# A change to a kernel

A Trainium2 kernel in Tile for eight cores. Each change is traced through the code before it is run; then its result is given, and at the end why.

## The inputs

From the reference program:

~~~python
D_MODEL = 1024
BATCH = 1
SEQ = 512
DEPTH = 1
CONV_C = 1024
CONV_W = 31
FOX_HEADS = 16
FOX_HD = 64
FOX_W = FOX_HEADS * FOX_HD
Q_BLOCK = 128
IN_SPLITS = (CONV_C, CONV_C, FOX_W, FOX_W, FOX_W, FOX_HEADS, D_MODEL, D_MODEL)
IN_COLS = sum(IN_SPLITS)
PEER_HEADS = 8
PEER_NKEYS = 128
PEER_EXPERTS = PEER_NKEYS * PEER_NKEYS
PEER_DK = 256
PEER_TOPK = 16
PEER_CHUNK = 128
EPS = 1e-6
NEG = -1e30
kernel_name = "hybrid_conv_fox_peer_block"
_drawn_inputs = setup_float32
def setup_float32(seed: int = 0) -> dict:
    key = jax.random.key(0)
    ks = jax.random.split(key, 20)
    f32 = jnp.float32
    D = D_MODEL
    nrm = lambda k, shape, s: jax.random.normal(k, shape, f32) * s
    return {
        "x": nrm(ks[0], (BATCH, SEQ, D), 1.0),
        "norm1_g": 1.0 + nrm(ks[1], (D,), 0.02),
        "w_in": nrm(ks[2], (D, IN_COLS), D ** -0.5),
        "conv_w": nrm(ks[3], (CONV_W, CONV_C), CONV_W ** -0.5),
        "conv_b": nrm(ks[4], (CONV_C,), 0.02),
        "conv_ln_g": 1.0 + nrm(ks[5], (CONV_C,), 0.02),
        "conv_ln_b": nrm(ks[6], (CONV_C,), 0.02),
        "w_conv_out": nrm(ks[7], (CONV_C, D), CONV_C ** -0.5),
        "fox_bf": 1.0 + 4.0 * jax.random.uniform(ks[8], (FOX_HEADS,), f32),
        "w_fox_out": nrm(ks[9], (FOX_W, D), FOX_W ** -0.5),
        "w_out": nrm(ks[10], (D, D), D ** -0.5),
        "norm2_g": 1.0 + nrm(ks[11], (D,), 0.02),
        "peer_wq": nrm(ks[12], (D, PEER_HEADS * PEER_DK), D ** -0.5),
        "peer_k1": nrm(ks[13], (PEER_HEADS, PEER_NKEYS, PEER_DK // 2), (PEER_DK // 2) ** -0.5),
        "peer_k2": nrm(ks[14], (PEER_HEADS, PEER_NKEYS, PEER_DK // 2), (PEER_DK // 2) ** -0.5),
        "peer_u": nrm(ks[15], (PEER_EXPERTS, D), D ** -0.5),
        "peer_v": nrm(ks[16], (PEER_EXPERTS, D), PEER_HEADS ** -0.5),
        "normf_g": 1.0 + nrm(ks[17], (D,), 0.02),
    }
def setup_float32(seed=0):
    import zlib
    import numpy as np
    out = dict(_drawn_inputs(seed))
    spreads = {}
    factors = {'norm1_g': 2.818,
     'conv_ln_g': 11.544,
     'conv_ln_b': 12.207,
     'normf_g': 8.245,
     'conv_b': 5.343,
     'norm2_g': 4.913}
    for name, (base, spread) in spreads.items():
        noise = np.random.default_rng([zlib.crc32(name.encode()), seed]).standard_normal(out[name].shape)
        drawn = base * np.exp(spread * noise) if base else spread * noise
        out[name] = __import__('jax').numpy.asarray(drawn.astype(out[name].dtype))
    for name, factor in factors.items():
        out[name] = (out[name] * factor).astype(out[name].dtype)
    return out
def setup_inputs():
    return {k: jnp.asarray(v).astype(jnp.bfloat16) for k, v in setup_float32(0).items()}
~~~

## The kernel

This version passes the check below. Lines that stand in the diff are not repeated here, as marked.

~~~python
from contextlib import ExitStack
import concourse.bass as bass
import concourse.tile as tile
from concourse import mybir
ALL = ("core_a", "core_b", "hbm")
BF = mybir.dt.bfloat16
F32 = mybir.dt.float32
U32 = mybir.dt.uint32
AF = mybir.ActivationFunctionType
OP = mybir.AluOpType
AX = mybir.AxisListType
def input_shard_spec():
    return {
        "conv_w": (None, ALL),
        "conv_b": (ALL,),
        "fox_bf": (ALL,),
        "peer_wq": (None, ALL),
        "peer_k1": (ALL, None, None),
        "peer_k2": (ALL, None, None),
        "peer_u": (ALL, None),
        "peer_v": (ALL, None),
    }
def bc(ap, shape):
    return ap.to_broadcast(shape)
def kernel(tc, ins, outs):
    nc = tc.nc
    with nc.allow_low_precision(reason="bf16 matmul operands"), ExitStack() as es:
        E = mybir.EngineType
        es.enter_context(tc.manual_schedule(engines={E.PE, E.Activation, E.DVE, E.SP}))
        _body(tc, nc, ins, outs[0], es)
def _body(tc, nc, ins, out, es):
    D, T, P = 1024, 512, 128
# ... lines 33 to 39 stand in the diff
    rcv_g = keep.tile([P, 8, 2, 64], BF, name="rcv_g")
    snd_c = keep.tile([P, 8, 64], BF, name="snd_c")
    rcv_c = keep.tile([P, 8, 64], BF, name="rcv_c")
    snd_o = keep.tile([P, 8, 64], BF, name="snd_o")
    rcv_o = keep.tile([P, 8, 64], BF, name="rcv_o")
    h2T = keep.tile([P, 8, 64], BF, name="h2T")
    h2all = keep.tile([P, 8, 8, 64], BF, name="h2all")
    scr = keep.tile([1, 8, 8], BF, name="scr")
    col = es.enter_context(ExitStack())
    ctx = {}
    ctx["cc"] = col.enter_context(tc.collective(
        replica_groups=group, shared_outs=[rcv_c[:], rcv_g[:], rcv_o[:], h2all[:]], sems=4))
    sem = list(ctx["cc"].sems)
    def send(k, dst, src, **pat):
        inc = ctx["cc"].remote_dma_broadcast_einops(dst[:], src, remote_sem=sem[k], **pat)
        return lambda: ctx["cc"].wait_inc(sem[k], inc, acquire=[dst[:]])
    late = es.enter_context(tc.sbuf_pool(name="late", bufs=1, side="right"))
    prestk = es.enter_context(ExitStack())
    pre = prestk.enter_context(tc.sbuf_pool(name="pre", bufs=1, side="right"))
    mid = es.enter_context(ExitStack())
    mp = mid.enter_context(tc.sbuf_pool(name="mid", bufs=1))
    early = es.enter_context(ExitStack())
    ep = early.enter_context(tc.sbuf_pool(name="early", bufs=1, side="right"))
    nc.scalar.preload_act_table_set("natural_log_exp_and_others")
    xt = [ep.tile([P, D], BF, name=f"xt{i}") for i in range(4)]
    for i in range(4):
        nc.sync.dma_start(out=xt[i][:], in_=x[i * P:(i + 1) * P, :])
    crow = keep.tile([64, P], BF, name="crow")
    for i, nm in enumerate(["norm1_g", "norm2_g", "conv_ln_g", "conv_ln_b"]):
        nc.scalar.dma_start(out=crow[i * 8:(i + 1) * 8, :], in_=ins[nm].rearrange("(k p) -> k p", p=P))
    nc.scalar.dma_start(out=crow[32:63, :], in_=ins["conv_w"][:, :])
    nc.scalar.dma_start(out=crow[63:64, :], in_=ins["conv_b"][:].unsqueeze(0))
    bfb = keep.tile([P, 2], BF, name="bfb")
# ... lines 73 to 96 stand in the diff
    wq = keep.tile([P, 8, 256], BF, name="wq")
    nc.sync.dma_start(out=wq[:], in_=ins["peer_wq"].rearrange("(k p) c -> p k c", p=P))
    kn = keep.tile([P, 2, P], BF, name="kn")
# ... lines 100 to 110 stand in the diff
    warm = keep.tile([P, 512], BF, name="warm")
    nc.vector.memset(warm[:], 0.0)
    ident = keep.tile([P, P], BF, name="ident")
    nc.gpsimd.memset(ident[:], 0.0)
    nc.gpsimd.affine_select(out=ident[:], in_=ident[:], pattern=[[-1, P]], compare_op=OP.not_equal,
# ... lines 116 to 121 stand in the diff
                            fill=0.0, base=0, channel_multiplier=-1)
    cmask = keep.tile([P, P], BF, name="cmask")
    nc.gpsimd.memset(cmask[:], 0.0)
    nc.gpsimd.affine_select(out=cmask[:], in_=cmask[:], pattern=[[-1, P]], compare_op=OP.is_ge,
                            fill=-1e30, base=0, channel_multiplier=1)
    selb = keep.tile([6, 2, P], BF, name="selb")
    sela = keep.tile([6, 2], BF, name="sela")
    nc.vector.tensor_add(sela[:], ident[0:6, 0:2], ident[0:6, 2:4])
    nc.vector.tensor_add(sela[:], sela[:], ident[0:6, 4:6])
    nc.vector.tensor_copy(selb[:], bc(sela[:].unsqueeze(2), [6, 2, P]))
    pair = keep.tile([P, P], F32, name="pair")
    nc.vector.tensor_copy(pair[:, 0:64], ident[:, 0:64])
    nc.vector.tensor_add(pair[:, 0:64], pair[:, 0:64], ident[:, 64:128])
    nc.vector.tensor_copy(pair[:, 64:128], pair[:, 0:64])
    iou = keep.tile([P, P], U32, name="iou")
    nc.gpsimd.iota(iou[:], pattern=[[1, P]], base=0, channel_multiplier=0)
    iota2 = keep.tile([P, P, 2], BF, name="iota2")
    nc.vector.tensor_copy(iota2[:], bc(iou[:].unsqueeze(2), [P, P, 2]))
    M7, M14 = 0xFFFFFF80, 0xFFFFC000
    cst = keep.tile([P, 2], U32, name="cst")
    nc.vector.memset(cst[:, 0:1], M7)
    nc.vector.memset(cst[:, 1:2], M14)
    ps = es.enter_context(tc.psum_pool(name="ps", bufs=1))
    def acc(shape=(P, 512), dt=F32, tag="acc", bufs=4):
        return ps.tile(list(shape), dt, tag=tag, bufs=bufs, name="ps_" + tag)
    def trp(shape, dt=BF):
        return ps.tile(list(shape), dt, tag="tr", bufs=2, name="ps_tr")
    pw = acc()
    for _ in range(8):
        nc.tensor.matmul(pw[:], warm[:, 0:P], warm[:], start=True, stop=True)
    cps = trp([P, 64])
    nc.tensor.transpose(cps[:], crow[:], ident[0:64, 0:64])
    cvec = keep.tile([P, 64], F32, name="cvec")
    nc.vector.tensor_copy(cvec[:], cps[:])
    gs12 = keep.tile([P, 16], F32, name="gs12")
    nc.vector.tensor_scalar(gs12[:], cvec[:, 0:16], 32.0, None, OP.mult)
    lgs = keep.tile([P, 8], F32, name="lgs")
    nc.vector.tensor_scalar(lgs[:], cvec[:, 16:24], 16.0, None, OP.mult)
    lbs = keep.tile([P, 8], F32, name="lbs")
    nc.vector.tensor_scalar(lbs[:], cvec[:, 24:32], 0.5, None, OP.mult)
# ... lines 162 to 174 stand in the diff
        ts = slice(i * P, (i + 1) * P)
# ... lines 176 to 200 stand in the diff
    for b in range(2):
        pv = acc((P, 2, 130))
        for i in range(2):
            for k in range(8):
                nc.tensor.matmul(pv[:, i, :], hT[:, k, (2 * b + i) * P:(2 * b + i + 1) * P], w_v[:, k, :],
                                 start=(k == 0), stop=(k == 7))
        nc.vector.tensor_tensor(fz[:, 2 * b:2 * b + 2, :], pv[:, :, 128:130], bc(bfb[:].unsqueeze(1), [P, 2, 2]), OP.add)
        nc.scalar.copy(vv[:, 2 * b:2 * b + 2, :], pv[:, :, 0:128])
    fn = ep.tile([P, 4, 2], F32, name="fn")
    nc.vector.scalar_tensor_tensor(fn[:], fz[:], -1.0, fz[:], OP.mult, OP.min)
    nc.scalar.activation(fn[:], fn[:], AF.Exp)
    nc.scalar.activation(fn[:], fn[:], AF.Ln, bias=1.0)
    nc.scalar.preload_act_table_set("exp_and_others")
    fl = ep.tile([P, 4, 2], F32, name="fl")
    nc.vector.scalar_tensor_tensor(fl[:], fz[:], 0.0, fn[:], OP.min, OP.subtract)
    def split3(dst, src):
        nc.vector.tensor_copy(dst[:, :, 0, :], src[:])
        nc.vector.tensor_tensor(src[:], src[:], dst[:, :, 0, :], OP.subtract)
        nc.vector.tensor_copy(dst[:, :, 1, :], src[:])
# ... lines 220 to 246 stand in the diff
        qt, hl = 3 - u // 2, u % 2
        N = (qt + 1) * P
        hs = slice(hl * 64, hl * 64 + 64)
        sp = acc()
        nc.tensor.matmul(sp[:, 0:N], qT[hs, qt * P:(qt + 1) * P], kT[hs, 0:N], start=True, stop=False)
        nc.tensor.matmul(sp[:, 0:N], selb[:, hl, :], ncp[:, 0:N], start=False, stop=False)
        nc.tensor.matmul(sp[:, qt * P:N], ident[:], cmask[:], start=False, stop=True)
        nm = ep.tile([P, 1], F32, name="nm", bufs=4)
        nc.vector.tensor_reduce(nm[:], sp[:, 0:N], AX.X, OP.max, negate=True)
        pr = ep.tile([P, T], BF, name="pr", bufs=3)
        rs = ep.tile([P, 1], F32, name="rs", bufs=4)
        nc.scalar.activation(pr[:, 0:N], sp[:, 0:N], AF.Exp, bias=nm[:], accum_out=rs[:])
# ... lines 259 to 268 stand in the diff
            nc.tensor.transpose(pt[:, kt * P:(kt + 1) * P], pr[:, kt * P:(kt + 1) * P], ident[:])
        pts = ep.tile([P, T], BF, name="pts", bufs=2)
        if u % 2:
# ... lines 272 to 306 stand in the diff
        nc.vector.scalar_tensor_tensor(yT[:], ex[:], 1.0, xc[:], OP.add, OP.mult)
        ln["yT"] = yT
    UT = [keep.tile([P, 8, P], BF, name=f"UT{j}") for j in range(16)]
# ... lines 310 to 382 stand in the diff
    for k in range(8):
        for h in range(2):
            nc.tensor.matmul(px[h * 64:(h + 1) * 64, :], mix[:, k, :], wo[:, k, h * 512:(h + 1) * 512],
                             start=(k == 0), stop=(k == 7))
    x2 = late.tile([P, 512], F32, name="x2")
    nc.vector.scalar_tensor_tensor(x2[:], px[:], 0.5, x_own[:], OP.mult, OP.add)
    mid.close()
    vp = es.enter_context(tc.sbuf_pool(name="vp", bufs=1, reuse_waits="tile"))
    V = [vp.tile([P, D], BF, name=f"V{j}") for j in range(16)]
    grcv = [vp.tile([P, 8, 16, 16], BF, name=f"grcv{i}") for i in range(4)]
    junk = pre.tile([P, 512], BF, name="junk")
    ss2 = late.tile([P, 1], F32, name="ss2")
    nc.scalar.activation(junk[:], x2[:], AF.Square, accum_out=ss2[:])
    utr(2)
    pp = acc((P, 1), tag="sm", bufs=1)
    nc.tensor.matmul(pp[:], pair[:], ss2[:], start=True, stop=True)
    utr(3)
    rr = late.tile([P, 1], F32, name="rr")
    nc.scalar.activation(rr[:], pp[:], AF.Ln, bias=deps[:])
    nc.scalar.activation(rr[:], rr[:], AF.Exp, scale=-0.5)
    h2 = pre.tile([P, 512], BF, name="h2")
    nc.vector.tensor_scalar(h2[:], x2[:], rr[:], None, OP.mult)
    pt2 = trp([P, 4, P])
    for j in range(4):
        nc.tensor.transpose(pt2[:, j, :], h2[:, j * P:(j + 1) * P], ident[:])
# ... lines 408 to 415 stand in the diff
    for r in range(1, 8):
        nc.vector.tensor_add(s16[:, 112:128], s16[:, 112:128], ident[:, r * 16:(r + 1) * 16])
    sx = keep.tile([P, 2, 4, 240], BF, name="sx")
    nc.vector.memset(sx[:], 0.0)
    for h in range(2):
        nc.vector.tensor_copy(sx[:, h, :, 112:128], ident[:, h * 64:(h + 1) * 64].rearrange("p (i t) -> p i t", i=4))
    quad = keep.tile([P, 8, 16], F32, name="quad")
    nc.vector.tensor_copy(quad[:], bc(s16[:, 112:128].unsqueeze(1), [P, 8, 16]))
# ... lines 424 to 430 stand in the diff
    prestk.close()
    fin = es.enter_context(tc.sbuf_pool(name="fin", bufs=1, side="right", reuse_waits="tile"))
    rcv_e = fin.tile([P, 3, 64], BF, name="rcv_e")
    prcv = [fin.tile([P, D], BF, name=f"prcv{i}") for i in range(4)]
    orcv = [fin.tile([P, D], BF, name=f"orcv{i}") for i in range(4)]
    aT = fin.tile([P, 16, 4, P], BF, name="aT")
    ctx["cc"] = col.enter_context(tc.collective(
        replica_groups=group, shared_outs=[rcv_e[:], *[t[:] for t in grcv], *[t[:] for t in prcv], *[t[:] for t in orcv]],
        sems=13))
    sem[4:] = list(ctx["cc"].sems)
    qTT = late.tile([P, 2, 512], BF, name="qTT")
    for a in range(2):
        pqq = acc()
        for k in range(8):
# ... lines 445 to 452 stand in the diff
        for i in range(2):
            for a in range(2):
                nc.tensor.matmul(psc[:, i, a, :], qTT[:, a, (2 * b + i) * P:(2 * b + i + 1) * P], kTT[:, a, :],
                                 start=True, stop=True)
        nc.vector.scalar_tensor_tensor(
            sc[:, 2 * b:2 * b + 2].rearrange("p i a n -> p (i a) n").bitcast(U32),
            psc[:].rearrange("p i a n -> p (i a) n").bitcast(U32), cst[:, 0:1],
            bc(iou[:].unsqueeze(1), [P, 4, P]), OP.bitwise_and, OP.bitwise_or)
    v16 = late.tile([P, 4, 2, 16], F32, name="v16")
    sc2 = late.tile([P, 4, 2, P], F32, name="sc2")
    for i in range(4):
        for a in range(2):
            nc.vector.max(v16[:, i, a, 0:8], sc[:, i, a, :])
            nc.vector.match_replace(sc2[:, i, a, :], v16[:, i, a, 0:8], sc[:, i, a, :], -3e38)
            nc.vector.max(v16[:, i, a, 8:16], sc2[:, i, a, :])
    m1 = late.tile([P, 4], F32, name="m1")
    nc.vector.scalar_tensor_tensor(m1[:], v16[:, :, 0, 0], 1.0, v16[:, :, 1, 0], OP.add, OP.add)
    va = late.tile([P, 4, 16], F32, name="va")
    nc.vector.tensor_tensor(va[:], v16[:, :, 0, :], bc(m1[:].unsqueeze(2), [P, 4, 16]), OP.subtract)
    ib = late.tile([P, 4, 2, 16], U32, name="ib")
    nc.vector.tensor_scalar(ib[:, :, 0, :], v16[:, :, 0, :].bitcast(U32), 127, 7, OP.bitwise_and, OP.logical_shift_left)
    nc.vector.tensor_scalar(ib[:, :, 1, :], v16[:, :, 1, :].bitcast(U32), 127, None, OP.bitwise_and)
    NC = 50
    cand = late.tile([P, 4, NC], F32, name="cand")
    cidx = late.tile([P, 4, NC], U32, name="cidx")
    o = 0
    for a0, na, nb in ((0, 1, 16), (1, 1, 8), (2, 1, 5), (3, 1, 4), (4, 1, 3), (5, 3, 2), (8, 8, 1)):
        n = na * nb
        for dst, sa, sb, op in ((cand, va[:], v16[:, :, 1, :], OP.add), (cidx, ib[:, :, 0, :], ib[:, :, 1, :], OP.bitwise_or)):
            d = dst[:, :, o:o + n]
            if na == 1:
                i0, i1 = bc(sa[:, :, a0:a0 + 1], [P, 4, nb]), sb[:, :, 0:nb]
            elif nb == 1:
                i0, i1 = sa[:, :, a0:a0 + na], bc(sb[:, :, 0:1], [P, 4, na])
            else:
                d = d.rearrange("p i (a b) -> p i a b", b=nb)
                i0, i1 = bc(sa[:, :, a0:a0 + na].unsqueeze(3), [P, 4, na, nb]), bc(sb[:, :, 0:nb].unsqueeze(2), [P, 4, na, nb])
            nc.vector.tensor_tensor(d, i0, i1, op)
        o += n
    nc.vector.scalar_tensor_tensor(cand[:].bitcast(U32), cand[:].bitcast(U32), cst[:, 1:2], cidx[:], OP.bitwise_and, OP.bitwise_or)
    c16 = late.tile([P, 4, 16], F32, name="c16")
    cand2 = late.tile([P, 4, NC], F32, name="cand2")
    for i in range(4):
        nc.vector.max(c16[:, i, 0:8], cand[:, i, :])
        nc.vector.match_replace(cand2[:, i, :], c16[:, i, 0:8], cand[:, i, :], -3e38)
        nc.vector.max(c16[:, i, 8:16], cand2[:, i, :])
    ek = late.tile([P, 3, 4, 16], BF, name="ek")
    ei = late.tile([P, 2, 4, 16], U32, name="ei")
    nc.vector.tensor_scalar(ei[:, 0], c16[:].bitcast(U32), 7, 127, OP.logical_shift_right, OP.bitwise_and)
    nc.vector.tensor_scalar(ei[:, 1], c16[:].bitcast(U32), 127, None, OP.bitwise_and)
# ... lines 503 to 514 stand in the diff
            nc.tensor.matmul(pa[:], UT[j][:, k, :], h2all[:, :, k, :], start=(k == 0), stop=(k == 7))
        nc.scalar.activation(aT[:, j].rearrange("p i (r t) -> p i r t", r=8),
                             pa[:].rearrange("p r (i t) -> p i r t", i=4), AF.Gelu_apprx_tanh)
    esnd = late.tile([16, 8, 3, 64], BF, name="esnd")
    def idx_send():
        pe0 = trp([16, 2, T])
        pe1 = trp([16, T])
        for c in range(3):
            for i in range(4):
                d = (pe0[:, c, :] if c < 2 else pe1[:])[:, i * P:(i + 1) * P]
                nc.tensor.transpose(d, ek[:, c, i, :], ident[:])
        for c in range(3):
            s = pe0[:, c, :] if c < 2 else pe1[:]
            nc.vector.tensor_copy(esnd[:, :, c, :], s.rearrange("k (s t) -> k s t", s=8))
        send(4, rcv_e, esnd[:], rearrange="R k S c t -> S (R k) c t")()
    gw = {}
    def onehot(i):
        oa = fin.tile([P, 8, P, 2], BF, name="oa", bufs=2)
        ob = fin.tile([P, 8, P, 2], BF, name="ob", bufs=2)
        shp = [P, 8, P, 2]
        io = bc(iota2[:].unsqueeze(1), shp)
        e = [bc(rcv_e[:, c, i * 16:(i + 1) * 16].rearrange("p (b u) -> p b u", u=2).unsqueeze(2), shp) for c in range(3)]
        nc.vector.tensor_tensor(oa[:], io, e[1], OP.is_equal)
        nc.vector.tensor_tensor(ob[:], io, e[0], OP.is_equal)
        nc.vector.tensor_tensor(ob[:], ob[:], e[2], OP.mult)
        gw[i] = (oa, ob)
    def gmat(i):
        oa, ob = gw[i]
        gsn = fin.tile([P, 8, 16, 16], BF, name="gsn", bufs=2)
        gv = gsn[:].rearrange("p s j t -> p (s j) t")
        for tq in range(4):
            pg = acc((P, 4, P))
            for u in range(4):
                t = tq * 4 + u
                nc.tensor.matmul(pg[:, u, :], oa[:, t // 2, :, t % 2], ob[:, t // 2, :, t % 2], start=True, stop=True)
            nc.scalar.copy(gv[:, :, tq * 4:tq * 4 + 4], pg[:].rearrange("p u e -> p e u"))
        gw[i] = send(5 + i, grcv[i], gsn[:], rearrange="R p S j t -> S p R j t")
    def gmul(i):
        gw[i]()
        av = aT[:, :, i, :].rearrange("p j (r t) -> p j r t", r=8)
        nc.vector.tensor_tensor(av, av, grcv[i][:].rearrange("p r j t -> p j r t"), OP.mult)
    def vtile(i):
        psnd = fin.tile([P, D], BF, name="psnd", bufs=2)
        for h in range(2):
            pv_ = acc()
            for j in range(16):
                nc.tensor.matmul(pv_[:], aT[:, j, i, :], V[j][:, h * 512:(h + 1) * 512], start=(j == 0), stop=(j == 15))
            if h:
                nc.vector.tensor_copy(psnd[:, h * 512:(h + 1) * 512], pv_[:])
            else:
                nc.scalar.copy(psnd[:, h * 512:(h + 1) * 512], pv_[:])
        gw[i] = send(9 + i, prcv[i], psnd[:], rearrange="R (S t) f -> S (R t) f")
    def tail(i):
        py = ps.tile([P, P], F32, tag="po", bufs=1, name="ps_o")
        for q in range(8):
            w = slice(112 - 16 * q, 240 - 16 * q)
            for s in range(2):
                nc.tensor.matmul(py[:], sx[:, q // 4, i, w], x2h[:, s, (q % 4) * P:(q % 4 + 1) * P],
                                 start=(q == 0 and s == 0), stop=False)
        gw[i]()
        for q in range(8):
            nc.tensor.matmul(py[:], s16[:, 112 - 16 * q:240 - 16 * q], prcv[i][:, q * P:(q + 1) * P],
                             start=False, stop=(q == 7))
        jk = late.tile([P, P], BF, name="jk")
        st = late.tile([P, 1], F32, name="st", bufs=2)
        nc.scalar.activation(jk[:], py[:], AF.Square, accum_out=st[:])
        pq_ = acc((P, 1), tag="sm", bufs=1)
        nc.tensor.matmul(pq_[:], quad[:].rearrange("p q m -> p (q m)"), st[:], start=True, stop=True)
        rf = late.tile([P, 1], F32, name="rf", bufs=2)
        nc.scalar.activation(rf[:], pq_[:], AF.Ln, bias=deps[:])
        nc.scalar.activation(rf[:], rf[:], AF.Exp, scale=-0.5)
        osn = fin.tile([P, P], BF, name="osn", bufs=2)
# ... lines 587 to 611 stand in the diff
    vtile(1)
    tail(0)
    gmul(2)
    vtile(2)
    tail(1)
    gmul(3)
    vtile(3)
    tail(2)
    tail(3)
~~~

## The check

Each version is built for the chip and then run in the instruction-level simulator with its race detector on. The run must end, and the outputs must be finite and agree with the reference within bounds. A version can fail by a data race, a semaphore race, a deadlock, NaN or inf, wrong values, a read of memory that it has not written, or a refusal by the build. The simulator fills memory that was never written with NaN and refuses most reads of bytes that still belong to an earlier tile. Tile gives a tile its slot at its first write; tiles of one tag take their slots in the order in which the code first writes them, while other ready work may be reordered; a deadlock over slots is found when the kernel is built.

## Change 1, to the kernel above

~~~diff
--- before.py
+++ after.py
@@ -33,7 +33,6 @@
     EPS = 1e-6
     x = ins["x"].rearrange("b s d -> (b s) d")
     w_in = ins["w_in"]
-    pid = nc.sync.partition_id()
     group = [list(range(8))]
     keep = es.enter_context(tc.sbuf_pool(name="keep", bufs=1))
     snd_g = keep.tile([P, 8, 2, 64], BF, name="snd_g")
@@ -73,24 +72,29 @@
     nc.scalar.dma_start(out=bfb[:], in_=ins["fox_bf"][:].unsqueeze(0).to_broadcast([P, 2]))
     def wcol(t, off, n):
         nc.sync.dma_start(out=t, in_=w_in[:, bass.ds(pid * n + off, n)].rearrange("(k p) c -> p k c", p=P))
+    pid = nc.sync.partition_id()
     wt = {}
-    for nm, off in (("ag", 1024), ("av", 0), ("q", 2048), ("k", 3072)):
+    def wproj(nm, off):
         wt[nm] = ep.tile([P, 8, P], BF, name="w_" + nm)
         wcol(wt[nm][:], off, P)
+    wproj("q", 2048)
+    wproj("k", 3072)
     w_v = ep.tile([P, 8, 130], BF, name="w_v")
+    wcol(w_v[:, :, 128:130], 5120, 2)
     wcol(w_v[:, :, 0:128], 4096, P)
-    wcol(w_v[:, :, 128:130], 5120, 2)
-    for nm, off in (("ga", 5136), ("gb", 6160)):
-        wt[nm] = ep.tile([P, 8, P], BF, name="w_" + nm)
-        wcol(wt[nm][:], off, P)
+    wproj("ag", 1024)
+    wproj("av", 0)
+    wproj("ga", 5136)
+    wproj("gb", 6160)
     wco = mp.tile([P, 8, D], BF, name="wco")
     wfo = mp.tile([P, 8, D], BF, name="wfo")
     wo = mp.tile([P, 8, D], BF, name="wo")
     def big(t, nm):
         for h in range(4):
             nc.sync.dma_start(out=t[:, 2 * h:2 * h + 2, :], in_=ins[nm][h * 256:(h + 1) * 256, :].rearrange("(k p) c -> p k c", p=P))
+    big(wfo, "w_fox_out")
     big(wco, "w_conv_out")
-    big(wfo, "w_fox_out")
+    big(wo, "w_out")
     x_own = keep.tile([P, 512], BF, name="x_own")
     for h in range(2):
         nc.sync.dma_start(out=x_own[h * 64:(h + 1) * 64, :], in_=x[bass.ds(pid * 64, 64), h * 512:(h + 1) * 512])
@@ -100,11 +104,6 @@
     nc.sync.dma_start(out=kn[:, 0], in_=ins["peer_k1"][0])
     nc.sync.dma_start(out=kn[:, 1], in_=ins["peer_k2"][0])
     gf = keep.tile([P, P], BF, name="gf")
-    for h in range(8):
-        nc.sync.dma_start(out=gf[h * 16:(h + 1) * 16, :],
-                          in_=ins["normf_g"][h * P:(h + 1) * P].unsqueeze(0).to_broadcast([16, P]))
-    mhalf = keep.tile([P, 64], F32, name="mhalf")
-    nc.gpsimd.memset(mhalf[:], -0.5)
     DEPS = D * EPS
     deps = keep.tile([P, 1], F32, name="deps")
     nc.vector.memset(deps[:], DEPS)
@@ -116,6 +115,8 @@
                             fill=1.0, base=0, channel_multiplier=1)
     ones = keep.tile([P, P], BF, name="ones")
     nc.vector.memset(ones[:], 1.0)
+    onesf = keep.tile([P, P], F32, name="onesf")
+    nc.vector.memset(onesf[:], 1.0)
     tri = keep.tile([P, 2, P], BF, name="tri")
     nc.gpsimd.memset(tri[:], -1.0)
     nc.gpsimd.affine_select(out=tri[:, 0, :], in_=tri[:, 0, :], pattern=[[1, P]], compare_op=OP.is_ge,
@@ -162,13 +163,18 @@
     hT = ep.tile([P, 8, T], BF, name="hT")
     zc = ep.tile([P, T + 30], BF, name="zc")
     nc.vector.memset(zc[:, 0:30], 0.0)
-    for i in range(4):
-        ss = ep.tile([P, 1], F32, name="ssx", bufs=4)
-        sqx = ep.tile([P, D], BF, name="sqx")
-        nc.scalar.activation(sqx[:], xt[i][:], AF.Square, accum_out=ss[:])
-        nc.scalar.activation(ss[:], ss[:], AF.Ln, bias=deps[:])
-        nc.scalar.activation(ss[:], ss[:], AF.Exp, scale=-0.5)
-        nc.vector.tensor_scalar(xt[i][:], xt[i][:], ss[:], None, OP.mult)
+    ssx = [ep.tile([P, 1], F32, name=f"ssx{i}") for i in range(4)]
+    def xsq(i):
+        sq = ep.tile([P, D], BF, name="sqx", tag="tmp2", bufs=2)
+        if i % 2:
+            nc.vector.scalar_tensor_tensor(sq[:], xt[i][:], 1.0, xt[i][:], OP.mult, OP.mult, accum_out=ssx[i][:])
+        else:
+            nc.scalar.activation(sq[:], xt[i][:], AF.Square, accum_out=ssx[i][:])
+    def xr(i):
+        nc.scalar.activation(ssx[i][:], ssx[i][:], AF.Ln, bias=deps[:])
+        nc.scalar.activation(ssx[i][:], ssx[i][:], AF.Exp, scale=-0.5)
+    def xt_(i):
+        nc.vector.tensor_scalar(xt[i][:], xt[i][:], ssx[i][:], None, OP.mult)
         pt = trp([P, 8, P])
         for k in range(8):
             nc.tensor.transpose(pt[:, k, :], xt[i][:, k * P:(k + 1) * P], ident[:])
@@ -176,25 +182,33 @@
         nc.vector.tensor_tensor(hT[:, 0:5, ts], pt[:, 0:5, :], bc(gs12[:, 0:5].unsqueeze(2), [P, 5, P]), OP.mult)
         for k in range(5, 8):
             nc.scalar.activation(hT[:, k, ts], pt[:, k, :], AF.Copy, scale=gs12[:, k:k + 1])
-    nc.scalar.preload_act_table_set("exp_and_others")
+    xsq(0)
+    xr(0)
+    xsq(1)
+    xr(1)
+    xsq(2)
+    xt_(0)
+    xr(2)
+    xsq(3)
+    xt_(1)
+    xr(3)
+    xt_(2)
+    xt_(3)
     dg = ep.tile([P, 31, P], BF, name="dg")
     for k in range(31):
         nc.gpsimd.tensor_scalar(dg[:, k, :], ident[:], cvec[:, 32 + k:33 + k], 0.5, OP.mult, OP.mult)
-    def proj(w):
-        p_ = acc()
-        for k in range(8):
-            nc.tensor.matmul(p_[:], w[:, k, :], hT[:, k, :], start=(k == 0), stop=(k == 7))
+    def proj(w, p_=None, c=slice(0, T), dep=None):
+        p_ = p_ or acc()
+        for k in range(8):
+            nc.tensor.matmul(p_[:, c], w[:, k, :], hT[:, k, c], start=(k == 0), stop=(k == 7))
         return p_
-    pag = proj(wt["ag"])
-    tg = ep.tile([P, T], F32, name="tg")
-    nc.scalar.activation(tg[:], pag[:], AF.Tanh, scale=0.5)
-    pav = proj(wt["av"])
-    nc.vector.scalar_tensor_tensor(zc[:, 30:], tg[:], 1.0, pav[:], OP.add, OP.mult)
     qT = ep.tile([P, T], BF, name="qT")
     kT = ep.tile([P, T], BF, name="kT")
-    pq = proj(wt["q"])
+    pq = proj(wt["q"], c=slice(0, 256))
+    pk = proj(wt["k"], c=slice(0, 256))
+    proj(wt["q"], pq, c=slice(256, 512))
     nc.scalar.activation(qT[:], pq[:], AF.Copy, scale=0.125)
-    pk = proj(wt["k"])
+    proj(wt["k"], pk, c=slice(256, 512))
     nc.vector.tensor_copy(kT[:], pk[:])
     vv = ep.tile([P, 4, P], BF, name="vv")
     fz = ep.tile([P, 4, 2], F32, name="fz")
@@ -220,27 +234,32 @@
         nc.vector.tensor_tensor(dst[:, :, 2, :], src[:], dst[:, :, 1, :], OP.subtract)
     l3 = ep.tile([P, 4, 3, 2], BF, name="l3")
     split3(l3, fl)
-    pc = acc()
-    for k in range(31):
-        nc.tensor.matmul(pc[:], dg[:, k, :], zc[:, k:k + T], start=(k == 0), stop=(k == 30))
-        if k == 15:
-            pcum = acc((P, 4, 6), tag="sm", bufs=1)
-            for i in range(4):
-                for a in range(i + 1):
-                    nc.tensor.matmul(pcum[:, i, :], tri[:, 0 if a == i else 1, :], l3[:, a].rearrange("p s h -> p (s h)"),
-                                     start=(a == 0), stop=(a == i))
-            cs = ep.tile([P, 4, 2], F32, name="cs")
-            nc.vector.reduce_sum(cs[:], pcum[:].rearrange("p i (s h) -> p i h s", h=2), AX.X)
-            c3 = ep.tile([P, 4, 3, 2], BF, name="c3")
-            split3(c3, cs)
-        if k == 24:
-            pn = trp([6, T])
-            for i in range(4):
-                nc.tensor.transpose(pn[:, i * P:(i + 1) * P], c3[:, i].rearrange("p s h -> p (s h)"), ident[:])
-            ncp = ep.tile([6, T], BF, name="ncp")
-            nc.vector.tensor_copy(ncp[:], pn[:])
-    nc.scalar.activation(snd_c[:], pc[:].rearrange("p (s t) -> p s t", s=8), AF.Identity, bias=cvec[:, 63:64])
-    w_c = send(0, rcv_c, snd_c[:], rearrange="R p S t -> S p R t")
+    pag = proj(wt["ag"])
+    pcum = acc((P, 4, 6), tag="sm", bufs=1)
+    for i in range(4):
+        for a in range(i + 1):
+            nc.tensor.matmul(pcum[:, i, :], tri[:, 0 if a == i else 1, :], l3[:, a].rearrange("p s h -> p (s h)"),
+                             start=(a == 0), stop=(a == i))
+    cs = ep.tile([P, 4, 2], F32, name="cs")
+    nc.vector.reduce_sum(cs[:], pcum[:].rearrange("p i (s h) -> p i h s", h=2), AX.X)
+    c3 = ep.tile([P, 4, 3, 2], BF, name="c3")
+    split3(c3, cs)
+    tg = ep.tile([P, T], F32, name="tg", tag="tmp2", bufs=2)
+    nc.scalar.activation(tg[:], pag[:], AF.Tanh, scale=0.5)
+    nc.scalar.preload_act_table_set("natural_log_exp_and_others")
+    pav = proj(wt["av"])
+    pn = trp([6, T])
+    for i in range(4):
+        nc.tensor.transpose(pn[:, i * P:(i + 1) * P], c3[:, i].rearrange("p s h -> p (s h)"), ident[:])
+    ncp = ep.tile([6, T], BF, name="ncp")
+    nc.vector.tensor_copy(ncp[:], pn[:])
+    nc.vector.scalar_tensor_tensor(zc[:, 30:], tg[:], 1.0, pav[:], OP.add, OP.mult)
+    pcs = []
+    def conv(k0, k1):
+        if k0 == 0:
+            pcs.append(acc())
+        for k in range(k0, k1):
+            nc.tensor.matmul(pcs[0][:], dg[:, k, :], zc[:, k:k + T], start=(k == 0), stop=(k == 30))
     po = ps.tile([P, T], F32, tag="po", bufs=1, name="ps_o")
     prs = {}
     def att_s(u):
@@ -259,10 +278,10 @@
         nc.vector.reciprocal(rs[:], rs[:])
         nc.vector.tensor_scalar(pr[:, 0:N], pr[:, 0:N], rs[:], None, OP.mult)
         prs[u] = pr
+    pts_ = {}
     def att_t(u):
         qt, hl = 3 - u // 2, u % 2
         N = (qt + 1) * P
-        hs = slice(hl * 64, hl * 64 + 64)
         pr = prs[u]
         pt = trp([P, T])
         for kt in range(qt + 1):
@@ -272,35 +291,39 @@
             nc.vector.tensor_copy(pts[:, 0:N], pt[:, 0:N])
         else:
             nc.scalar.copy(pts[:, 0:N], pt[:, 0:N])
+        pts_[u] = pts
+    def att_v(u):
+        qt, hl = 3 - u // 2, u % 2
+        hs = slice(hl * 64, hl * 64 + 64)
         for kt in range(qt + 1):
-            nc.tensor.matmul(po[hs, qt * P:(qt + 1) * P], vv[:, kt, hs], pts[:, kt * P:(kt + 1) * P],
+            nc.tensor.matmul(po[hs, qt * P:(qt + 1) * P], vv[:, kt, hs], pts_[u][:, kt * P:(kt + 1) * P],
                              start=(kt == 0), stop=(kt == qt))
     def gateproj(i, nm):
         p_ = proj(wt[nm])
-        nc.scalar.activation(snd_g[:, :, i, :], p_[:].rearrange("p (s t) -> p s t", s=8), AF.Tanh, scale=0.5)
+        nc.scalar.copy(snd_g[:, :, i, :], p_[:].rearrange("p (s t) -> p s t", s=8))
     ln = {}
     def ln_a():
-        mps = acc((P, 64), tag="sm", bufs=1)
-        for k in range(8):
-            nc.tensor.matmul(mps[:], ones[:], rcv_c[:, k, :], start=(k == 0), stop=(k == 7))
+        sq = pre.tile([P, 8, 64], F32, name="sq", tag="f", bufs=2)
+        nc.scalar.activation(sq[:], rcv_c[:], AF.Square)
+        mps = acc((P, 2, 64), tag="sm", bufs=1)
+        for k in range(8):
+            nc.tensor.matmul(mps[:, 0, :], ones[:], rcv_c[:, k, :], start=(k == 0), stop=(k == 7))
+        for k in range(8):
+            nc.tensor.matmul(mps[:, 1, :], onesf[:], sq[:, k, :], start=(k == 0), stop=(k == 7))
         mean = pre.tile([P, 64], F32, name="mean")
-        nc.scalar.mul(mean[:], mps[:], 1.0 / D)
+        nc.vector.tensor_scalar(mean[:], mps[:, 0, :], 1.0 / D, None, OP.mult)
         xc = pre.tile([P, 8, 64], F32, name="xc", tag="f", bufs=2)
         nc.vector.tensor_tensor(xc[:], rcv_c[:], bc(mean[:].unsqueeze(1), [P, 8, 64]), OP.subtract)
-        xq = pre.tile([P, 8, 64], BF, name="xq")
-        nc.scalar.activation(xq[:], xc[:], AF.Square)
-        ln["xc"], ln["xq"] = xc, xq
-    def ln_b():
-        xc = ln["xc"]
-        vps = acc((P, 64), tag="sm", bufs=1)
-        for k in range(8):
-            nc.tensor.matmul(vps[:], ones[:], ln["xq"][:, k, :], start=(k == 0), stop=(k == 7))
         rstd = pre.tile([P, 64], F32, name="rstd")
-        nc.scalar.activation(rstd[:], vps[:], AF.Identity, bias=deps[:])
-        nc.gpsimd.tensor_tensor(rstd[:], rstd[:], mhalf[:], OP.pow)
+        nc.vector.tensor_tensor(mean[:], mean[:], mps[:, 0, :], OP.mult)
+        nc.vector.tensor_tensor(rstd[:], mps[:, 1, :], mean[:], OP.subtract)
+        nc.vector.tensor_scalar(rstd[:], rstd[:], 0.0, None, OP.max)
+        nc.scalar.activation(rstd[:], rstd[:], AF.Ln, bias=deps[:])
+        nc.scalar.activation(rstd[:], rstd[:], AF.Exp, scale=-0.5)
+        nc.scalar.preload_act_table_set("exp_and_others")
+        nc.vector.tensor_tensor(xc[:], xc[:], bc(lgs[:].unsqueeze(2), [P, 8, 64]), OP.mult)
         nc.vector.tensor_tensor(xc[:], xc[:], bc(rstd[:].unsqueeze(1), [P, 8, 64]), OP.mult)
-        for k in range(8):
-            nc.vector.tensor_scalar(xc[:, k, :], xc[:, k, :], lgs[:, k:k + 1], lbs[:, k:k + 1], OP.mult, OP.add)
+        nc.vector.tensor_tensor(xc[:], xc[:], bc(lbs[:].unsqueeze(2), [P, 8, 64]), OP.add)
         ex = pre.tile([P, 8, 64], F32, name="ex", tag="f", bufs=2)
         nc.scalar.activation(ex[:], xc[:], AF.Tanh)
         yT = pre.tile([P, 8, 64], BF, name="yT")
@@ -310,73 +333,98 @@
     U3 = ins["peer_u"].rearrange("(j p) d -> p j d", p=P)
     uns = {}
     def uload(j):
-        uns[j] = pre.tile([P, D], BF, name="un", bufs=4)
+        uns[j] = late.tile([P, D], BF, name="un", bufs=4)
         nc.sync.dma_start(out=uns[j][:], in_=U3[:, j, :])
-    def utr(j):
+    def utr(j, act=False):
         for b in range(2):
             pt = trp([P, 4, P])
             for k in range(4):
                 kk = b * 4 + k
                 nc.tensor.transpose(pt[:, k, :], uns[j][:, kk * P:(kk + 1) * P], ident[:])
-            if b:
-                nc.scalar.copy(UT[j][:, 4:8, :], pt[:])
+            if b or act:
+                nc.scalar.copy(UT[j][:, 4 * b:4 * b + 4, :], pt[:])
             else:
                 nc.vector.tensor_copy(UT[j][:, 0:4, :], pt[:])
     def after(k, ap):
         nc.sync.dma_start(out=scr[0:1, k, :], in_=ap)
     att_s(0)
+    conv(0, 4)
     att_s(1)
+    conv(4, 8)
     att_s(2)
-    w_c()
-    after(0, rcv_c[0:1, 0, 0:8])
-    big(wo, "w_out")
-    gateproj(0, "ga")
+    conv(8, 11)
     att_t(0)
+    conv(11, 14)
+    att_v(0)
     att_s(3)
-    gateproj(1, "gb")
-    w_g = send(1, rcv_g, snd_g[:], rearrange="R p S i t -> S p R i t")
+    conv(14, 16)
     att_t(1)
+    conv(16, 19)
+    att_v(1)
     att_s(4)
-    ln_a()
+    conv(19, 21)
     att_t(2)
+    conv(21, 24)
+    att_v(2)
     att_s(5)
+    conv(24, 26)
     att_t(3)
+    conv(26, 31)
+    nc.scalar.activation(snd_c[:], pcs[0][:].rearrange("p (s t) -> p s t", s=8), AF.Identity, bias=cvec[:, 63:64])
+    w_c = send(0, rcv_c, snd_c[:], rearrange="R p S t -> S p R t")
+    att_v(3)
     att_s(6)
     att_t(4)
     att_s(7)
-    ln_b()
+    att_v(4)
     att_t(5)
+    att_v(5)
     att_t(6)
+    att_v(6)
     att_t(7)
+    att_v(7)
+    nc.scalar.copy(snd_o[:], po[:].rearrange("p (s t) -> p s t", s=8))
+    w_o = send(2, rcv_o, snd_o[:], rearrange="R p S t -> S p R t")
+    gateproj(0, "ga")
+    gateproj(1, "gb")
+    w_g = send(1, rcv_g, snd_g[:], rearrange="R p S i t -> S p R i t")
+    w_c()
+    ln_a()
+    w_o()
+    w_g()
+    tgg = pre.tile([P, 8, 2, 64], BF, name="tgg")
+    nc.scalar.activation(tgg[:], rcv_g[:], AF.Tanh, scale=0.5)
     nc.scalar.preload_act_table_set("natural_log_exp_and_others")
-    nc.scalar.copy(snd_o[:], po[:].rearrange("p (s t) -> p s t", s=8))
-    w_g()
-    w_o = send(2, rcv_o, snd_o[:], rearrange="R p S t -> S p R t")
-    w_o()
     early.close()
     after(1, rcv_o[0:1, 0, 0:8])
-    for j in range(16):
+    uload(0)
+    uload(1)
+    after(0, rcv_g[0:1, 0, 0, 0:8])
+    for j in range(2, 13):
+        uload(j)
+    after(2, h2all[0:1, 0, 0, 0:8])
+    for j in range(13, 16):
         uload(j)
     yT = ln["yT"]
+    pyb = acc((P, 8, 64))
+    for m in range(8):
+        for k in range(8):
+            nc.tensor.matmul(pyb[:, m, :], wfo[:, k, m * P:(m + 1) * P], rcv_o[:, k, :], start=(k == 0), stop=(k == 7))
     pya = acc((P, 8, 64))
     for m in range(8):
         for k in range(8):
             nc.tensor.matmul(pya[:, m, :], wco[:, k, m * P:(m + 1) * P], yT[:, k, :], start=(k == 0), stop=(k == 7))
+    mb = pre.tile([P, 8, 64], F32, name="mb", tag="f", bufs=2)
+    nc.vector.scalar_tensor_tensor(mb[:], tgg[:, :, 1, :], 1.0, pyb[:], OP.add, OP.mult)
+    ma = pre.tile([P, 8, 64], F32, name="ma", tag="f", bufs=2)
+    nc.vector.scalar_tensor_tensor(ma[:], tgg[:, :, 0, :], 1.0, pya[:], OP.add, OP.mult)
+    mix = pre.tile([P, 8, 64], BF, name="mix")
+    nc.vector.tensor_add(mix[:], ma[:], mb[:])
     kTT = late.tile([P, 2, P], BF, name="kTT")
     ptk = trp([P, 2, P])
     for a in range(2):
         nc.tensor.transpose(ptk[:, a, :], kn[:, a, :], ident[:])
     nc.vector.tensor_copy(kTT[:], ptk[:])
-    ma = pre.tile([P, 8, 64], F32, name="ma", tag="f", bufs=2)
-    nc.vector.scalar_tensor_tensor(ma[:], rcv_g[:, :, 0, :], 1.0, pya[:], OP.add, OP.mult)
-    pyb = acc((P, 8, 64))
-    for m in range(8):
-        for k in range(8):
-            nc.tensor.matmul(pyb[:, m, :], wfo[:, k, m * P:(m + 1) * P], rcv_o[:, k, :], start=(k == 0), stop=(k == 7))
-    mb = pre.tile([P, 8, 64], F32, name="mb", tag="f", bufs=2)
-    nc.vector.scalar_tensor_tensor(mb[:], rcv_g[:, :, 1, :], 1.0, pyb[:], OP.add, OP.mult)
-    mix = pre.tile([P, 8, 64], BF, name="mix")
-    nc.vector.tensor_add(mix[:], ma[:], mb[:])
     utr(0)
     utr(1)
     px = acc()
@@ -408,8 +456,6 @@
     nc.vector.tensor_tensor(h2T[:].rearrange("p (h j) t -> p h j t", h=2), pt2[:].rearrange("p j (h t) -> p h j t", h=2),
                             bc(gs12[:, 8:16].rearrange("p (h j) -> p h j", h=2).unsqueeze(3), [P, 2, 4, 64]), OP.mult)
     w_h = send(3, h2all, h2T[:], repeat="R p k t -> S p R k t")
-    gfs = keep.tile([P, P], F32, name="gfs")
-    nc.vector.tensor_scalar(gfs[:], gf[:], 32.0, None, OP.mult)
     s16 = keep.tile([P, 240], BF, name="s16")
     nc.vector.memset(s16[:], 0.0)
     nc.vector.tensor_copy(s16[:, 112:128], ident[:, 0:16])
@@ -424,7 +470,7 @@
     x2h = late.tile([P, 2, 512], BF, name="x2h")
     nc.vector.tensor_copy(x2h[:, 0, :], x2[:])
     nc.vector.tensor_tensor(x2h[:, 1, :], x2[:], x2h[:, 0, :], OP.subtract)
-    for j in range(4, 16):
+    for j in range(4, 13):
         utr(j)
     w_h()
     col.close()
@@ -445,8 +491,10 @@
             nc.tensor.matmul(pqq[:], wq[:, k, a * P:(a + 1) * P], h2all[:, :, k, :], start=(k == 0), stop=(k == 7))
         nc.scalar.copy(qTT[:, a, :], pqq[:])
     for j in range(16):
-        nc.sync.dma_start(out=V[j][:], in_=ins["peer_v"][j * P:(j + 1) * P, :]) if j else after(2, h2all[0:1, 0, 0, 0:8])
-    nc.sync.dma_start(out=V[0][:], in_=ins["peer_v"][0:P, :])
+        nc.sync.dma_start(out=V[j][:], in_=ins["peer_v"][j * P:(j + 1) * P, :])
+    for h in range(8):
+        nc.sync.dma_start(out=gf[h * 16:(h + 1) * 16, :],
+                          in_=ins["normf_g"][h * P:(h + 1) * P].unsqueeze(0).to_broadcast([16, P]))
     sc = late.tile([P, 4, 2, P], F32, name="sc")
     for b in range(2):
         psc = acc((P, 2, 2, P))
@@ -503,12 +551,13 @@
     nc.vector.tensor_copy(ek[:, 0:2], ei[:])
     ge = late.tile([P, 4, 16], F32, name="ge")
     nc.vector.tensor_tensor(ge[:], c16[:], bc(c16[:, :, 0:1], [P, 4, 16]), OP.subtract)
-    nc.scalar.activation(ge[:], ge[:], AF.Exp)
-    nc.scalar.preload_act_table(AF.Gelu_apprx_tanh)
-    gs = late.tile([P, 4], F32, name="gs")
-    nc.vector.reduce_sum(gs[:], ge[:], AX.X)
-    nc.vector.reciprocal(gs[:], gs[:])
-    nc.vector.tensor_tensor(ek[:, 2], ge[:], bc(gs[:].unsqueeze(2), [P, 4, 16]), OP.mult)
+    def gates():
+        nc.scalar.activation(ge[:], ge[:], AF.Exp)
+        nc.scalar.preload_act_table(AF.Gelu_apprx_tanh)
+        gs = late.tile([P, 4], F32, name="gs")
+        nc.vector.reduce_sum(gs[:], ge[:], AX.X)
+        nc.vector.reciprocal(gs[:], gs[:])
+        nc.vector.tensor_tensor(ek[:, 2], ge[:], bc(gs[:].unsqueeze(2), [P, 4, 16]), OP.mult)
     def hu(j):
         pa = acc((P, 8, 64))
         for k in range(8):
@@ -587,25 +636,37 @@
         nc.vector.scalar_tensor_tensor(osn[:], py[:], rf[:], gfs[:], OP.mult, OP.mult)
         send(13 + i, orcv[i], osn[:], repeat="R (q t) f -> S (R t) (q f)", sizes={"q": 8})()
         nc.sync.dma_start(out=out.rearrange("b (r i t) f -> (b i) r t f", r=8, i=4)[i], in_=orcv[i][:])
-    for j in range(7):
+    nc.scalar.preload_act_table(AF.Gelu_apprx_tanh)
+    for j in range(4):
         hu(j)
+    utr(13, True)
+    hu(4)
+    utr(14, True)
+    hu(5)
+    utr(15, True)
+    hu(6)
+    gates()
+    hu(7)
     idx_send()
-    for j in range(7, 11):
-        hu(j)
+    hu(8)
+    hu(9)
+    hu(10)
     onehot(0)
     gmat(0)
     hu(11)
     onehot(1)
+    hu(12)
     gmat(1)
-    hu(12)
     hu(13)
     onehot(2)
     gmat(2)
     hu(14)
     onehot(3)
+    hu(15)
     gmat(3)
-    hu(15)
     nc.scalar.preload_act_table_set("natural_log_exp_and_others")
+    gfs = keep.tile([P, P], F32, name="gfs")
+    nc.vector.tensor_scalar(gfs[:], gf[:], 32.0, None, OP.mult)
     gmul(0)
     vtile(0)
     gmul(1)
~~~

### Trace

1. Hunks in order.
 - `pid` moves below `wcol`; weight loads are reordered; `big(wo, ...)` moves earlier.
 - `gf` loads move late; `mhalf` goes; `onesf` comes.
 - The x norm splits into `xsq`, `xr`, `xt_` with tag `tmp2`; `proj` gains a column slice.
 - The q/k projections run in halves; the conv is cut into `conv(k0, k1)` between attention units; `att_v` is split off.
 - Gates are sent raw, and tanh is taken after receipt.
 - Layernorm uses sum of squares in bank `sm`.
 - `un` moves from `pre` to `late`; `after(0)` and `after(2)` change place; `utr(13..15)`, `gates()` and `gfs` move later.

2. `pid`. Is it read before it is set? `wcol` is a closure, first called by `wproj("q", 2048)` after `pid = nc.sync.partition_id()`. `x_own` comes later still. The name is bound.

3. x norm. `sq` in `tmp2` has 2 slots of 2048 bytes, and `tg` takes a third turn with 512 fp32, also 2048. `ssx0`, `ssx2` are written by ScalarE, `ssx1`, `ssx3` by VectorE with an fp32 `accum_out`. `xt_(0)` scales `xt[0]` in place after `xsq(0)` has read it and `xr(0)` has written `ssx[0]`. For i=3, `xsq(3)`, `xr(3)`, `xt_(3)` keep that order. Each value is produced before use.

4. Half projections. `proj(wt["q"], c=slice(0, 256))` runs k=0..7 and finishes its group. The second call on `pq` starts again at k=0 on columns 256..511. Does that `start` destroy the first half? The Trainium skill's PSUM page says `first_mm` clears the bits of the bank and not its data. Nothing accumulates onto columns 0..255 afterwards, so those sums survive. `pk` is in another bank.

5. Conv across attention. `pcs[0]` stays in an `acc` slot from `conv(0, 4)` to `conv(26, 31)`. Ranges are 0-4, 4-8, 8-11, 11-14, 14-16, 16-19, 19-21, 21-24, 24-26, 26-31: all 31 taps, start at 0, stop at 30. Can the other `acc` tiles block? Slots come from a free pool, so `att_s` has three slots left, and each `sp` is released after its max and Exp. `pr` has 3 slots: `att_s(3)` follows `att_t(0)`, `att_s(6)` follows `att_t(3)`, `att_s(7)` follows `att_t(4)`. `pts` has 2 slots: `att_t(4)` follows `att_v(2)` and `att_v(3)`. No circular wait shows.

6. Layernorm. With S the channel sum, `mean` is S/D, then `mean * mps0` is S²/D, and `mps1 - S²/D` is the centred sum of squares; Ln with `deps` and Exp at -0.5 give its inverse root. `lgs` holds 16g, which is half of 32g, and `lbs` holds half of b, matching the old affine. `mean` is overwritten only after `xc` used it, on the same engine in order. Tag `f`: sq, xc, ex, mb, ma. `ex` takes the slot of `sq` after its matmuls; `mb` takes that of `xc` after `yT`. Two groups in one `sm` bank are consecutive, so the second clear costs nothing.

7. Tables. Tanh for `tg` runs with `exp_and_others`; `natural_log_exp_and_others` is loaded for attention and Ln; `exp_and_others` returns for `ex` and `tgg`. `gates()` runs Exp after a Gelu preload and then preloads Gelu again; its table membership on the page is not complete, but a load is put before an activation needing one.

8. Space. Rounded to 32 bytes, `keep` is 67168 and `late` is 31712 with 8192 for `un`. At the early peak `mid` is 49152, `pre` 10752, `ep` 53728: 212512 in all, against about 212,800. At the end `vp` is 49152 and `fin` 62336: 210368. Both fit, the first by only about 300 bytes.

9. `un` and late transposes. Four slots: `uload(4)` waits for `utr(0)`, `uload(12)` for `utr(8)`, `uload(15)` for `utr(11)`. `utr(4..12)` run before `w_h()`, and `utr(13, True)` precedes `hu(13)`. `UT[j]` is filled before its matmul. `gf` is loaded before `gfs` is formed.

10. Moved `after` calls. Each is `nc.sync.dma_start(out=scr[0:1, k, :], in_=ap)`, a real read of received memory. `after(1, rcv_o...)` follows `w_o()`, and `after(0, rcv_g...)` follows `w_g()`; both waits acquire those tiles. Now `after(2, h2all[0:1, 0, 0, 0:8])`: who wrote `h2all` before it? The only writers are the eight cores' `w_h = send(3, h2all, h2T[:], ...)`, and the only acquiring wait is `w_h()`. Both stand later in the code, after x2, h2 and `h2T`. Formerly this read stood after `w_h()`, in the V loop.

11. Does something else order it? At run time SP reaches it behind `uload(12)`, hence after `utr(8)` on TensorE. `utr(4)`..`utr(8)` are issued after the transposes for `h2`, and none waits for semaphore `sem[3]`. So the read falls near the arrival of the remote writes. Dependencies are tracked from the order of the code, so this reader gets no wait on the later `w_h()`. An edge from the read to this core's own later send or wait could not hold back the other seven cores, which write this core's `h2all` on their own progress. The DMA page of the skill says order comes from the completion semaphore only, and this read waits on none for these bytes.

12. Consequence. Bytes `h2all[0, 0, 0, 0:8]` come from core 0's remote write (slot R = 0), and on the other seven cores the SP read is unordered with it. If the read is first, it also meets bytes never written, so a never-written read is the neighbouring form. The values land in `scr`, which feeds no output, so outputs stay right either way. Deadlock does not follow: SP is not made to wait, and TensorE goes on to `utr(12)`.

13. Weighing. The arithmetic, slots and bank groups close; the space margin is thin but positive. The one open access is `after(2, h2all...)` before the send and its wait, present on every schedule. The forecast is a data race between that read and the remote writes into `h2all`; an unwritten read is second, and a pass is left for the case that the collective's entry covers the tile in a way the lines do not show.

Verdict before the run: it fails with a data race (chance of passing: 30 in 100).

### Result

The version read memory that it had not written, or went out of bounds.

~~~text
concourse.bass_interp.WorkerFailure: Worker process crashed during simulation: 1 (exit code 1), 2 (exit code 1), 3 (exit code 1), 4 (exit code 1), 5 (exit code 1), 7 (exit code 1), 8 (exit code 1)
Worker 1 raised RuntimeError: Attempt to read data for sbuf tensor h2all_106 (id: 13) accessed memory that's uninitialized
(The other workers' errors are in this exception's `raised`, and on stderr.)
~~~

## Trying a fix

Steps 10 to 12 found it; step 12 names this form as second. Worker 1's uninitialized read of `h2all_106` is `after(2, h2all[0:1, 0, 0, 0:8])`, placed before `send(3, ...)` and `w_h()`. The read, with the three loads it gates, must follow that acquiring declaration.

~~~diff
--- before.py
+++ after.py
@@ -403,7 +403,4 @@
     for j in range(2, 13):
         uload(j)
-    after(2, h2all[0:1, 0, 0, 0:8])
-    for j in range(13, 16):
-        uload(j)
     yT = ln["yT"]
     pyb = acc((P, 8, 64))
@@ -491,4 +488,7 @@
             nc.tensor.matmul(pqq[:], wq[:, k, a * P:(a + 1) * P], h2all[:, :, k, :], start=(k == 0), stop=(k == 7))
         nc.scalar.copy(qTT[:, a, :], pqq[:])
+    after(2, h2all[0:1, 0, 0, 0:8])
+    for j in range(13, 16):
+        uload(j)
     for j in range(16):
         nc.sync.dma_start(out=V[j][:], in_=ins["peer_v"][j * P:(j + 1) * P, :])
~~~

The SP read now follows `w_h()` in the code, so it waits for the full count of `sem[3]`. Loads 13 to 15 still follow it and precede the V loads. Their slots were read by `utr(9)` to `utr(11)`, and `utr(13, True)` still comes later, so no circular wait arises. No tile or byte is added. The main risk is a later fault that the crash hid, in the late gates or the layernorm; a pass is more likely. Chance of passing: 83 in 100.

The patched version passed the check.

The run confirms that the unwritten read is gone and that no later fault was hidden; the patched version was not run on a chip. It cures the fault: the read now waits for the arrivals. Given up is the chance to load 13 to 15 before them; moving the read alone would keep that, so only the read, and not "the three loads it gates", must follow the declaration. One more slip: "step 12 names this form as second"; step 12 calls it "the neighbouring form", and step 13 ranks it second.

## Why change 1 failed

The deciding rule is settled from the tools' source: `wait_inc` as called here holds nothing itself; later accesses of the buffers in `acquire=[dst[:]]` wait, and an access earlier in the code does not. Before the change, the V loop issued this read at `j == 0`, behind `w_h()`.

On a chip the read would return stale or new bytes into `scr`. No printed line reads `scr`, so by the code the outputs are not harmed.

The trace in hindsight. The trace reached the faulty line in steps 10 and 11, but step 13 chose the wrong form: "a data race between that read and the remote writes into `h2all`; an unwritten read is second".

Step 12 saw that a read which comes first meets bytes never written. `h2all` in `keep` has no writer except `send(3, ...)`; no memset or load precedes it, so an early read meets NaN-filled memory and is refused at the access itself. That was visible in the printed code.

Step 8's totals are borne out so far that both versions were built, and step 5's finding of no circular wait agrees with that, since a deadlock over slots is found when the kernel is built. The pass of the patched version bears out the forecast's slot argument for loads 13 to 15.

To carry over. When a change moves a read of a remotely filled buffer ahead of the `wait_inc` that acquires it, check whether anything wrote those bytes earlier; if nothing did, forecast a read of unwritten memory before a race.
